# A change to a kernel

A Trainium2 kernel in raw Bass. Each change is traced through the code before it is run; then its result is given, and at the end why.

## The inputs

From the reference program:

~~~python
D_MODEL = 1024
BATCH = 1
SEQ = 256
DEPTH = 2
A_HEAD_DIM = 64
A_Q_HEADS = 8
A_KV_HEADS = 2
WINDOW = 128
ROPE_THETA = 10000.0
B_HEADS = 4
B_HEAD_DIM = 128
B_CONV = 4
B_CHUNK = 64
LRU_WIDTH = D_MODEL
LRU_BLOCKS = 4
LRU_CONV = 4
LRU_C = 8.0
D_FF = 4 * D_MODEL
A_Q_W = A_Q_HEADS * A_HEAD_DIM
A_KV_W = A_KV_HEADS * A_HEAD_DIM
B_W = B_HEADS * B_HEAD_DIM
HYB_SPLITS = (A_Q_W, A_KV_W, A_KV_W, 3 * B_W, B_W, B_HEADS, B_HEADS)
HYB_PROJ = A_Q_W + 2 * A_KV_W + 4 * B_W + 2 * B_HEADS
MIX_W = A_Q_W + B_W
N_HYB = (DEPTH + 1) // 2
N_REC = DEPTH // 2
DN_ALPHA = (2 * DEPTH) ** 0.25
DN_BETA = (8 * DEPTH) ** -0.25
LN_EPS = 1e-5
NORM_EPS = 1e-6
GRID_W = 64
CTX_LEN = 256
D_FF_2 = 4 * D_MODEL
N_MOD = 6
MLA_HEADS = 8
QK_NOPE = 64
QK_ROPE = 32
QK_DIM = QK_NOPE + QK_ROPE
V_DIM = 64
MLA_WIDTH = MLA_HEADS * V_DIM
Q_LORA = 256
KV_LORA = 128
AXIS_DIM = QK_ROPE // 2
Q_BLOCK = 128
SM_SCALE = 1.0 / math.sqrt(QK_DIM)
CONF_WIDTH = 256
CONF_K = 31
SC_WIDTH = 256
SC_K = 3
def setup_inputs(seed=0):
    out = dict(first_inputs(seed))
    for name, value in second_inputs(seed + 1).items():
        if name != "x":
            out[name + "_2"] = value
    return out
def setup_inputs(seed=0):
    import zlib
    import numpy as np
    out = dict(_drawn_inputs(seed))
    spreads = {}
    factors = {'hyb_sinks': 8.0,
     'hyb_a_log': 3.805,
     'hyb_norm_w': 8.0,
     'rec_conv_b': 3.165,
     'rec_b_a': 8.0,
     'rec_b_x': 8.0,
     'g_post_mix_2': 2.843,
     'g_post_mlp_2': 2.924,
     'g_q_2': 8.0,
     'g_kv_2': 3.548,
     'conf_dw_b_2': 7.486,
     'conf_ln_g_2': 4.164,
     'conf_ln_b_2': 8.0,
     'g_branch_2': 2.721}
    for name, (base, spread) in spreads.items():
        noise = np.random.default_rng([zlib.crc32(name.encode()), seed]).standard_normal(out[name].shape)
        drawn = base * np.exp(spread * noise) if base else spread * noise
        out[name] = __import__('jax').numpy.asarray(drawn.astype(out[name].dtype))
    for name, factor in factors.items():
        out[name] = (out[name] * factor).astype(out[name].dtype)
    return out
~~~

## The kernel

This version passes the check below. Parts that the changes do not touch are left out, as marked.

~~~python
import math
import numpy as np
import concourse.bass as bass
from concourse import mybir
F32 = mybir.dt.float32
F32R = mybir.dt.float32r
ALU = mybir.AluOpType
ACT = mybir.ActivationFunctionType
AX = mybir.AxisListType
P = 128
D = 1024
KT = D // P
SEQ = 256
CTX = 256
TB = SEQ + CTX
D_FF = 4096
DEPTH = 2
QUARTERS = D_FF // D
# ... lines 19 to 21 left out
A_DH = 64
A_HEADS = 8
B_HEADS = 4
# ... lines 25 to 28 left out
QK = 96
NOPE = 64
DV = 64
SM_SCALE = 1.0 / math.sqrt(QK)
# ... lines 33 to 35 left out
RAW_SLOTS = 8
SPLIT_SLOTS = 4
LEAD = SPLIT_SLOTS - 1
FIRST = 2
BANKS = 4
HYB_IN = 22
GATES = 4
# ... lines 43 to 57 stand in the diff
        _starts.append(len(UNIT_AT))
        for _ in range(_item):
            STREAM.append(("unit", len(UNIT_AT)))
            UNIT_AT.append(len(STREAM) - 1)
    else:
        MOD_RANGE[_item[0]] = range(len(MOD_AT), len(MOD_AT) + _item[1])
        for _ in range(_item[1]):
# ... lines 65 to 73 stand in the diff
    ("ln1_g", 2 * KT), ("ln1_b", 2 * KT), ("ln2_g", 2 * KT), ("ln2_b", 2 * KT),
    ("cond", 2 * KT), ("b_mod", DEPTH * N_MOD * KT),
    ("g_pre_mix", 2 * KT), ("g_post_mix", 2 * KT), ("g_pre_mlp", 2 * KT), ("g_post_mlp", 2 * KT),
    ("g_q", 4), ("g_kv", 2), ("conf_w", DEPTH * 2 * CONF_K), ("conf_b", 4), ("conf_g", 4), ("conf_beta", 4),
    ("sc_w", DEPTH * 2 * SC_K), ("g_branch", 2 * KT), ("tail", KT * 8),
]
PCOL, _at = {}, 0
for _name, _width in _PARAM_WIDTHS:
# ... lines 82 to 88 stand in the diff
    for name, width in widths:
        out[name] = at
        at += width
    return out, at
SCOL, N_SHARED = _columns(_SHARED)
HCOL, N_HYB = _columns(_HYB)
def program(nc, xT_in, ctxT_in, weights, params_in, shared_in, hyb_in, out):
    psum = nc.alloc_psum_tensor("psum", [P, 8, 512], F32)
    MODBANK = 7
    raw_ring = nc.alloc_sbuf_tensor("raw_ring", [P, RAW_SLOTS, D], F32)
    hi_ring = nc.alloc_sbuf_tensor("hi_ring", [P, SPLIT_SLOTS, D], F32R)
    lo_ring = nc.alloc_sbuf_tensor("lo_ring", [P, SPLIT_SLOTS, D], F32R)
    x = nc.alloc_sbuf_tensor("x", [P, KT, TB], F32)
    X_AT = (nc.sbuf_base + 31) // 32 * 32
    x_hi = nc.alloc_sbuf_tensor("x_hi", [P, KT, TB], F32R)
    x_lo = nc.alloc_sbuf_tensor("x_lo", [P, KT, TB], F32R)
    par = nc.alloc_sbuf_tensor("par", [P, N_PARAMS], F32)
    shared = nc.alloc_sbuf_tensor("shared", [P, N_SHARED], F32)
    ones = nc.alloc_sbuf_tensor("ones", [P, P], F32)
    eps = nc.alloc_sbuf_tensor("eps", [P, 2], F32)
    stat = nc.alloc_sbuf_tensor("stat", [P, TB], F32)
# ... lines 110 to 116 stand in the diff
    nc.alloc_sbuf_tensor("lam_place", [P, 6, KT], F32)
    SOFT_AT = (nc.sbuf_base + 31) // 32 * 32
    nc.alloc_sbuf_tensor("soft_place", [P, 4, 32], F32)
# ... lines 120 to 122 left out
    END = nc.sbuf_usable_end
# ... lines 124 to 167 left out
    h_o = h_gb[:, :, :].rearrange("p a b -> p (a b)").rearrange("p (h t) -> p h t", h=B_HEADS)
# ... lines 169 to 183 left out
    def pcol(name, i=0, n=1):
        return par[:, PCOL[name] + i:PCOL[name] + i + n]
    def hc(name, n=P, i=0):
        return h_const[:, HCOL[name] + i:HCOL[name] + i + n]
    def sc(name, n=P):
        return shared[:, SCOL[name]:SCOL[name] + n]
    ident = sc("ident")
    def bc(ap, n):
        return ap.unsqueeze(1).broadcast_to([P, n, ap.shape[1]])
    def bank(b, n=512):
        return psum[:, b, 0:n]
# ... lines 195 to 199 left out
    hi_ready, lo_ready, unit_done, mod_done = sem("hi_ready"), sem("lo_ready"), sem("unit_done"), sem("mod_done")
    drained = [sem(f"drained{b}") for b in range(BANKS)]
    x_loaded, shared_loaded, par_loaded, hyb_loaded, ctx_loaded = sem("x_loaded"), sem("shared_loaded"), sem("par_loaded"), sem("hyb_loaded"), sem("ctx_loaded")
    consts_set, split_hi, x_ready = sem("consts_set"), sem("split_hi"), sem("x_ready")
    pe_step, act_step, dve_step = sem("pe_step"), sem("act_step"), sem("dve_step")
    flags = {}
    def flag(name):
        if name not in flags:
            flags[name] = sem(name)
        return flags[name]
    class Link:
        def __init__(self, engine, step):
            self.engine, self.step, self.count = engine, step, 0
        def __call__(self, instruction):
            instruction.then_inc(self.step, 1)
            self.count += 1
            self.engine.wait_ge(self.step, self.count)
    now = {"exp": False}
    def exp_set():
        if not now["exp"]:
            nc.scalar.preload_act_table_set("natural_log_exp_and_others")
            now["exp"] = True
# ... lines 222 to 227 stand in the diff
                                hi_ring[:, u % SPLIT_SLOTS, :].bitcast(F32), ALU.subtract).then_inc(lo_ready, 1)
    def next_lo(dve, u):
        if u + LEAD < UNITS and u + LEAD not in AFTER_MODS:
            lo_split(dve, u + LEAD)
    def first_los(dve, u):
        for v in range(u, u + LEAD):
            lo_split(dve, v)
    def unit(pe, u, hi, lo, T, first=None, n=None, turn=None):
        n = u if n is None else n
        turn = u // BANKS if turn is None else turn
        pe.wait_ge(lo_ready, n + 1)
        if u >= BANKS:
            pe.wait_ge(drained[u % BANKS], turn)
        s = u % SPLIT_SLOTS
        for k in range(KT):
            if first:
                first(k)
            w_hi, w_lo = hi_ring[:, s, k * P:(k + 1) * P], lo_ring[:, s, k * P:(k + 1) * P]
            nc.tensor.matmul(bank(u % BANKS, T), w_hi, hi[:, k, 0:T], start=(k == 0), stop=False)
# ... lines 247 to 318 stand in the diff
        return h_small[:, i, a:b]
    def row2(i):
        return h_small[:, i, :].rearrange("p (t h) -> p t h", t=2)
# ... lines 322 to 327 left out
    def hyb_pe(pe):
# ... lines 329 to 335 left out
        for u in range(HYB_IN):
            unit(pe, u, x_hi, x_lo, SEQ, first=(lambda k: pe.wait_ge(x_ready, k + 1)) if u == 0 else None)
            if u == 5:
                pe.wait_ge(hyb_loaded, 16)
                pe.wait_ge(flag("g_ready"), 1)
                nc.tensor.matmul(psum[:, 4, 16:24], hc("tri"), row(G_STEP), start=True, stop=True).then_inc(flag("cumsum"), 1)
# ... lines 342 to 396 left out
        for level in range(1, len(DN_BLOCKS)):
# ... lines 398 to 448 left out
        last.then_inc(flag("o_sums"), 1)
        mods(pe, "o_sums")
        for f in range(2):
# ... lines 452 to 470 left out
            for t in range(4):
                h = f * 4 + t
                b = (h % 2) * A_DH
                o = psum[b:b + A_DH, 5 + h // 4, :].rearrange("p (n w) -> p n w", n=2)[:, (h // 2) % 2, :]
                v = [h_v[:, j, a:a + A_DH] for j in range(2)]
                nc.tensor.matmul(o[:, 0:P], v[0], h_pT[:, t, 0:P], start=True, stop=True)
# ... lines 477 to 490 stand in the diff
        exp_set()
        nc.scalar.activation(row(EXP_A, 0, 4), pcol("a_log", 0, 4), ACT.Exp).then_inc(flag("exp_abs"), 1)
        def silu(i):
            act.wait_ge(flag("conv_done"), i + 1)
            other_set()
            nc.scalar.activation(h_conv[:, i, :], h_conv[:, i, :], ACT.Silu).then_inc(flag("conv_silu"), 1)
# ... lines 497 to 501 left out
        def conv_rstd(n):
# ... lines 503 to 509 left out
            nc.scalar.activation(h_rs[:, :, :], h_rs[:, :, :], ACT.Exp, scale=-0.5).then_inc(flag("banks56_read"), 1)
        pending = []
        for u in range(HYB_IN):
            wait_unit(act, u)
            if u < HYB_TILES:
                nc.scalar.activation(h_pad[:, u, B_TAPS - 1:], bank(u % BANKS, SEQ), ACT.Copy).then_inc(drained[u % BANKS], 1)
                if 1 <= u <= 4:
                    silu(u - 1)
            elif u < 17:
                nc.scalar.activation(h_qk[:, u - 12, :], bank(u % BANKS, SEQ), ACT.Copy).then_inc(drained[u % BANKS], 1)
# ... lines 520 to 554 left out
        nc.scalar.activation(h_AT[:, :, :], cells(5, PAIRS, P), ACT.Copy).then_inc(flag("AT_ready"), 1)
        act.wait_ge(flag("qkT_ps"), 1)
        nc.scalar.activation(h_qkT[:, :, :], cells(3, PAIRS, P), ACT.Copy).then_inc(flag("qkT_ready"), 1)
        for level in range(1, len(DN_BLOCKS)):
            for dst, b, done, ready in ((h_Q, 0, "MT_ps", "MT_ready"), (h_TT, 5, "TT_ps", "TT_ready")):
                for part, half in enumerate(HALVES):
                    act.wait_ge(flag(done), 2 * level + part - 1)
                    nc.scalar.activation(dst[:, half[0]:half[-1] + 1, :], cells(b + part, PAIRS // 2, P), ACT.Copy).then_inc(flag(ready), 1)
        act.wait_ge(flag("u_ps"), 1)
        nc.scalar.activation(h_u[:, :, :], cells(0, PAIRS, P), ACT.Copy).then_inc(flag("u_ready"), 1)
        act.wait_ge(flag("S_ps"), 1)
        nc.scalar.activation(h_S[:, :, :], cells(3, 4, P), ACT.Copy).then_inc(flag("S_ready"), 1)
        act.wait_ge(flag("o_ps"), 1)
        nc.scalar.activation(h_sq[:, :, :], cells(5, 4, SEQ), ACT.Square).then_inc(flag("o_squares"), 1)
        act.wait_ge(flag("o_sums"), 1)
# ... lines 570 to 572 left out
        nc.scalar.activation(h_rs[:, :, :], h_rs[:, :, :], ACT.Exp, scale=-0.5).then_inc(flag("o_rstd"), 1)
        for f in range(2):
            act.wait_ge(flag("a_max"), f + 1)
            for i in range(8):
# ... lines 577 to 579 left out
                nc.scalar.activation(part, part, ACT.Exp, bias=h_soft[:, 1, i:i + 1],
                                     accum_out=h_soft[:, 2, i:i + 1]).then_inc(flag("a_exp"), 1)
            exp_set()
            nc.scalar.activation(h_soft[:, 3, :], h_soft[:, 3, :], ACT.Exp).then_inc(flag("a_exp"), 1)
# ... lines 584 to 591 stand in the diff
        link(nc.vector.memset(ones[:, :], 1.0))
        link(nc.vector.memset(eps[:, 0:1], LN_EPS))
        link(nc.vector.memset(cond[:, :, :], 0.0))
        nc.vector.memset(eps[:, 1:2], EPS).then_inc(consts_set, 1)
# ... lines 596 to 598 left out
        for k in range(KT):
            dve.wait_ge(split_hi, k + 1)
            nc.vector.tensor_tensor(x_lo[:, k, 0:SEQ], x[:, k, 0:SEQ], x_hi[:, k, 0:SEQ].bitcast(F32), ALU.subtract).then_inc(x_ready, 1)
# ... lines 602 to 695 left out
        for part in range(2):
            lower(1, part)
        for level in range(1, len(DN_BLOCKS)):
# ... lines 699 to 703 left out
            for part, half in enumerate(HALVES):
                dve.wait_ge(flag("TMT_ps"), 2 * level + part - 1)
                c = slice(half[0], half[-1] + 1)
                nc.vector.tensor_tensor(h_T[:, c, :], h_T[:, c, :], cells(2 + part, PAIRS // 2, P), ALU.subtract).then_inc(flag("T_ready"), 1)
# ... lines 708 to 714 left out
        nc.vector.tensor_tensor(h_vn[:, :, :], h_u[:, B_HEADS:, :], cells(4, 4, P), ALU.subtract).then_inc(flag("vn_ready"), 1)
# ... lines 716 to 718 left out
        nc.vector.tensor_tensor(h_o, cells(5, 4, SEQ), h_rs[:, :, :], ALU.mult).then_inc(flag("o_read"), 1)
        dve.wait_ge(flag("o_read"), 1)
        wait_drained(dve, HYB_IN - 1)
        nc.vector.scalar_tensor_tensor(h_o, h_o, pcol("norm_w"), h_z[:, :, :], ALU.mult, ALU.mult).then_inc(flag("o_gated"), 1)
        next_mods(dve, "o_sums")
        for f in range(2):
# ... lines 725 to 730 left out
            link(nc.vector.tensor_reduce(h_soft[:, 0, 4:8], h_p[:, :, P:3 * P], AX.X, ALU.max))
            two = lambda i: h_soft[:, i, :].rearrange("p (b t) -> p b t", b=2)
# ... lines 733 to 738 stand in the diff
            link(nc.vector.reciprocal(h_soft[:, 0, :], h_soft[:, 4, :]))
            for b, part in enumerate((h_p[:, :, 0:P], h_p[:, :, P:3 * P])):
                by = h_soft[:, 0, 4 * b:4 * b + 4].unsqueeze(2).broadcast_to([P, 4, part.shape[2]])
# ... lines 742 to 754 stand in the diff
            k = u - U_HOUT
            wait_unit(dve, u)
# ... lines 757 to 768 left out
    def norm_pe(pe, n, T, mean=None):
# ... lines 770 to 781 left out
    def norm_rstd_act(act, link, n, T, e):
# ... lines 783 to 786 left out
        nc.scalar.activation(rstd[:, 0:T], stat[:, 0:T], ACT.Exp, scale=-0.5).then_inc(flag("norm_rstd"), 1)
    def squares_act(act, n, T, src, name, at, place=None):
        for k in range(KT):
            act.wait_ge(flag(name), at + k + 1)
            nc.scalar.activation(sq[:, k, 0:T], src[:, k, 0:T], ACT.Square).then_inc(flag("norm_sq"), 1)
        if place:
            next_mods_act(act, place)
    def split_act(act, s, T, src, place=None):
# ... lines 795 to 802 stand in the diff
    def layer_norm_dve(dve, link, n, ln, g, b, s, ahead):
        T = SEQ
# ... lines 805 to 807 left out
        if ahead is not None:
            first_los(dve, ahead)
        dve.wait_ge(flag("norm_rstd"), n + 1)
        for k in range(KT):
# ... lines 812 to 816 left out
            else:
                last.then_inc(flag("normed_f32"), 1)
# ... lines 819 to 824 left out
    def modulated_dve(dve, link, n, T, l, part, s):
        dve.wait_ge(flag("norm_rstd"), n + 1)
        for k in range(KT):
# ... lines 828 to 831 left out
            last.then_inc(flag("normed_f32"), 1)
# ... lines 833 to 843 left out
    def mlp_pe(pe, m, base, T, s):
        with pe.Fori(0, QUARTERS) as i:
            turn = lambda u: i * 4 + u // BANKS
# ... lines 847 to 849 left out
            for j in range(KT):
                u = base + KT + j
                unit(pe, u, hid_hi, hid_lo, T,
                     first=(lambda k: pe.wait_ge(flag("hidden_ready"), i * KT + (KT * QUARTERS * m + k + 1))) if j == 0 else None,
                     n=i * 16 + u, turn=turn(u))
    def mlp_act(act, m, base, T):
        with act.Fori(0, QUARTERS) as i:
            for j in range(KT):
                u = base + j
                turn = i * 4 + u // BANKS
# ... lines 860 to 865 left out
    def mlp_dve(dve, m, base, T):
        for i in range(QUARTERS):
            first = base + 2 * KT * i
# ... lines 869 to 893 left out
    def rec_pe(pe, s):
# ... lines 895 to 897 left out
        for b in range(GATES):
# ... lines 899 to 904 left out
            for g, dst in enumerate((bank(u % BANKS), bank(4 + b % 2))):
                for m in range(2):
                    o = dst[:, m * SEQ:(m + 1) * SEQ]
                    for k in range(2):
                        c = (g * 4 + m * 2 + k) * P
                        w_hi, w_lo = hi_ring[:, u % SPLIT_SLOTS, c:c + P], lo_ring[:, u % SPLIT_SLOTS, c:c + P]
# ... lines 911 to 968 left out
    def rec_dve(dve, link, s):
# ... lines 970 to 979 left out
        def lo(k):
# ... lines 981 to 1017 left out
            nc.vector.tensor_tensor(r_q[:, k, :], r_q[:, k, :], r_gate[:, k, :], ALU.mult).then_inc(flag("normed_f32"), 1)
# ... lines 1019 to 1039 left out
    c_att_sq = Region(c_Q_at, END)("c_att_sq", [P, 4, TB])
# ... lines 1041 to 1045 left out
    c_o = r("c_o", [P, 4, TB])
# ... lines 1047 to 1078 left out
    def l2_pe(pe, L):
        l, T, S = L.l, L.T, L.S
# ... lines 1081 to 1089 left out
                nc.tensor.matmul(psum[0:QK, 6, 0:SEQ], sc("rot2")[0:QK, 0:QK], c_kr[0:QK, 0:SEQ], start=True,
                                 stop=True).then_inc(flag("kr_rot"), 1)
# ... lines 1092 to 1098 left out
        def place(j):
# ... lines 1100 to 1106 left out
        for h in range(HEADS):
            o = place(job + h)[0:NOPE, 0:TB]
            w_hi, w_lo = (ring[:, s, h * NOPE:(h + 1) * NOPE] for ring in (hi_ring, lo_ring))
# ... lines 1110 to 1112 left out
        for t in range(4):
            o = place(job + HEADS + t)
            c = slice(t * P, (t + 1) * P)
            w_hi, w_lo = (ring[:, s, 512:1024] for ring in (hi_ring, lo_ring))
# ... lines 1117 to 1119 left out
        for half in range(2):
# ... lines 1121 to 1124 left out
            for h in range(4):
                o = place(job + HEADS + 4 + 4 * half + h)[0:QK, 0:T]
                for k in range(2):
                    c = (2 * h + k) * QK
                    w_hi, w_lo = hi_ring[:, s, c:c + QK], lo_ring[:, s, c:c + QK]
# ... lines 1130 to 1137 left out
                last = nc.tensor.matmul(psum[0:QK, 4 + 2 * g + h // 2, (h % 2) * SEQ:(h % 2 + 1) * SEQ], sc("rot2")[0:QK, 0:QK],
                                        c_Q[0:QK, 4 * g + h, 0:SEQ], start=True, stop=True)
# ... lines 1140 to 1144 left out
        def scores(i):
            st, h = L.heads[i]
            first, n = keys(st)
# ... lines 1148 to 1164 left out
        def out_of(i):
            st, h = L.heads[i]
            first, n = keys(st)
# ... lines 1168 to 1178 left out
        def branch_pe(step):
# ... lines 1180 to 1192 left out
            if step == "rstd":
                pe.wait_ge(flag("branch_sq"), 3 * l + 2)
                pe.wait_ge(flag("branch_rstd"), 2 * l + 1)
# ... lines 1196 to 1200 left out
        for i in range(len(L.heads)):
# ... lines 1202 to 1204 left out
            if i + 2 < len(L.heads):
                scores(i + 2)
            if i:
                out_of(i - 1)
# ... lines 1209 to 1220 stand in the diff
        l, T, S = L.l, L.T, L.S
        for j, name in enumerate(ORDER):
            u = L.base + j
            i = int(name[1]) if name[1] in "01" else 0
            if j in (KV_SUM + 1, Q_SUM + 1):
# ... lines 1226 to 1233 left out
                nc.scalar.activation(rstd[:, 0:W], stat[:, 0:W], ACT.Exp, scale=-0.5).then_inc(flag("kvq_rstd"), 1)
# ... lines 1235 to 1246 left out
        wait_unit(act, L.base + L2_IN - 1)
        act.wait_ge(flag("kvq_normed"), 3 * l + 1)
        nc.scalar.activation(c_kh[:, :], c_kv[:, :], ACT.Copy).then_inc(flag("kvq_hi"), 1)
# ... lines 1250 to 1269 left out
        def exp(i):
# ... lines 1271 to 1274 left out
            for b in range(2):
                c = slice(2 * i + b, 2 * i + b + 1)
                exp_set()
                nc.scalar.activation(c_p[:, i % 2, b, 0:n * P], psum[:, 2 * (i % 2) + b, 0:n * P], ACT.Exp, bias=c_soft[:, 1, c],
                                     scale=SM_SCALE, accum_out=c_soft[:, 2, c]).then_inc(flag("p_exp"), 1)
        def branch_act(step):
# ... lines 1281 to 1287 left out
            if step in ("rstd", "last"):
# ... lines 1289 to 1292 left out
                nc.scalar.activation(rstd[:, 0:T], stat[:, 0:T], ACT.Exp, scale=-0.5).then_inc(flag("branch_rstd"), 1)
            if step == "rstd":
# ... lines 1295 to 1298 left out
                nc.scalar.activation(c_rstd[:, 0:T], c_stat[:, 0:T], ACT.Exp, scale=-0.5).then_inc(flag("sc_rstd"), 1)
            if step == "silu":
                for i in range(2):
                    act.wait_ge(flag("conf_scaled"), 2 * l + i + 1)
                    other_set()
                    link(nc.scalar.activation(c_conf[:, i, 0:T], c_conf[:, i, 0:T], ACT.Silu, scale=pcol("conf_g", 2 * l + i),
                                              bias=pcol("conf_beta", 2 * l + i)))
# ... lines 1306 to 1309 left out
        for i in range(len(L.heads)):
# ... lines 1311 to 1313 left out
            act.wait_ge(flag("pT_ps"), L.at + i + 1)
            if i >= 2:
                act.wait_ge(flag("o_head"), L.at + i - 1)
            nc.scalar.activation(c_pT[:, i % 2, 0:n * SEQ], cells(4, 8, P)[:, 0:2 * n, :].rearrange("p a b -> p (a b)"),
                                 ACT.Copy).then_inc(flag("pT_ready"), 1)
            if i + 2 < len(L.heads):
                exp(i + 2)
# ... lines 1321 to 1336 stand in the diff
            wait_unit(act, u)
            nc.scalar.activation(y[:, k, 0:T], bank(u % BANKS, T), ACT.Copy).then_inc(flag("y_ready"), 1)
# ... lines 1339 to 1342 left out
    def merged(k, T):
        return c_o[:, k, 0:T] if k < 4 else (c_conf[:, k - 4, 0:T] if k < 6 else c_sc[:, k - 6, 0:T])
    tap_done = []
    def l2_dve(dve, link, L):
        l, T, S = L.l, L.T, L.S
# ... lines 1348 to 1353 left out
        def split(ap):
            return ap.rearrange("p (s t) -> p s t", s=S)
        R = slice(NOPE, QK)
        cos2, sin2 = sc("cos2", SEQ)[R, :], sc("sin2", SEQ)[R, :]
# ... lines 1358 to 1445 left out
                nc.vector.tensor_copy(c_o[:, h // 2, st * SEQ:(st + 1) * SEQ], bank(6, SEQ)).then_inc(flag("o_heads_read"), 1)
        def branch_dve(step):
# ... lines 1448 to 1457 left out
            if step == "silu":
# ... lines 1459 to 1462 left out
                for i in range(2):
                    nc.vector.scalar_tensor_tensor(c_sc[:, i, 0:T], c_sc[:, i, 0:T], pcol("g_branch", KT * l + 6 + i), c_rstd[:, 0:T],
                                                   ALU.mult, ALU.mult).then_inc(flag("branch_normed"), 1)
            if step == "last":
                dve.wait_ge(flag("branch_rstd"), 2 * l + 2)
                for i in range(2):
                    nc.vector.scalar_tensor_tensor(c_conf[:, i, 0:T], c_conf[:, i, 0:T], pcol("g_branch", KT * l + 4 + i), rstd[:, 0:T],
                                                   ALU.mult, ALU.mult).then_inc(flag("branch_normed"), 1)
# ... lines 1471 to 1485 left out
        for i in range(len(L.heads)):
            if i in L.hooks:
                branch_dve(L.hooks[i])
            if i + 1 < len(L.heads):
                normalised(i + 1)
            if i + 2 < len(L.heads):
                top(i + 2)
            pair_out(i - 1)
            do_taps(L.taps)
# ... lines 1495 to 1512 stand in the diff
            next_lo(dve, u)
    def coef_dve(dve, link, l):
        n = N_MOD * KT
        c = coef[:, l].rearrange("p m k s -> p (m k) s")
        sums = mod_sums[:, 2 * n * l:2 * n * (l + 1)].rearrange("p (m s) -> p m s", s=2)
        link(nc.vector.tensor_tensor(c, sums, pcol("b_mod", n * l, n).unsqueeze(2).broadcast_to([P, n, 2]), ALU.add))
        for part, g in ((1, "g_pre_mix"), (4, "g_pre_mlp")):
            gain = pcol(g, KT * l, KT).unsqueeze(2).broadcast_to([P, KT, 2])
            link(nc.vector.scalar_tensor_tensor(coef[:, l, part], coef[:, l, part], 1.0, gain, ALU.add, ALU.mult))
        for part, g in ((2, "g_post_mix"), (5, "g_post_mlp")):
            gain = pcol(g, KT * l, KT).unsqueeze(2).broadcast_to([P, KT, 2])
            link(nc.vector.tensor_tensor(coef[:, l, part], coef[:, l, part], gain, ALU.mult))
    LAYERS = [Layer(l) for l in range(DEPTH)]
    with nc.Block() as block:
        @block.sync
        def _(sp):
            def first_turn(a, b):
                for s in range(a, b):
                    sp.dma_start(raw_ring[:, s, :], weights[s]).then_inc(raw_loaded[s], 16)
# ... lines 1532 to 1553 left out
        def _(pool):
            for u in range(UNITS):
                slot, turn = UNIT_AT[u] % RAW_SLOTS, UNIT_AT[u] // RAW_SLOTS
                pool.wait_ge(raw_loaded[slot], 16 * turn + 16)
                if u >= SPLIT_SLOTS:
                    pool.wait_ge(unit_done, u - SPLIT_SLOTS + 1)
                nc.gpsimd.tensor_scalar(hi_ring[:, u % SPLIT_SLOTS, :], raw_ring[:, slot, :], 1.0, 0.0, ALU.mult, ALU.add).then_inc(hi_ready, 1)
        @block.scalar
        def _(act):
# ... lines 1563 to 1580 left out
            for L in LAYERS:
                squares_act(act, L.norm, TB, x, "x_updated", L.updated - KT)
                norm_rstd_act(act, link, L.norm, TB, 1)
                split_act(act, L.split, TB, y, None if L.l else "pre_mix")
                l2_act(act, link, L)
# ... lines 1586 to 1592 stand in the diff
                    wait_drained(act, base + MLP_UNITS - KT + k)
                    nc.scalar.activation(sq[:, k, 0:L.T], y[:, k, 0:L.T], ACT.Square).then_inc(flag("norm_sq"), 1)
                norm_rstd_act(act, link, L.norm + 3, L.T, 1)
        @block.vector
        def _(dve):
# ... lines 1598 to 1606 left out
            mlp_dve(dve, 1, U_MLP2, SEQ)
            layer_norm_dve(dve, link, 3, 3, "ln2_g", "ln2_b", None, None)
            for L in LAYERS:
                if L.l == 0:
                    first_los(dve, U_L2)
                modulated_dve(dve, link, L.norm, TB, L.l, 0, L.split)
# ... lines 1613 to 1625 stand in the diff
                gated_dve(dve, link, L.norm + 3, L.T, L.l, 5)
        @block.tensor
        def _(pe):
            hyb_pe(pe)
            norm_pe(pe, 0, SEQ, (0, U_HOUT))
            mlp_pe(pe, 0, U_MLP1, SEQ, 0)
            norm_pe(pe, 1, SEQ, (1, U_MLP1 + MLP_UNITS - KT))
            rec_pe(pe, 1)
            norm_pe(pe, 2, SEQ, (2, U_ROUT))
            mlp_pe(pe, 1, U_MLP2, SEQ, 3)
            norm_pe(pe, 3, SEQ, (3, U_MLP2 + MLP_UNITS - KT))
            for L in LAYERS:
# ... lines 1638 to 1648 stand in the diff
    return np.asarray(v).reshape(-1, P).T
def _unit(w, rows, cols):
    part = w[rows, :][:, cols]
    return part.reshape(-1, P, part.shape[1]).transpose(1, 0, 2).reshape(P, -1)
def _column_units(w, start, count, rows=slice(0, D)):
# ... lines 1654 to 1662 left out
def _weight_stream(i):
# ... lines 1664 to 1667 left out
    for t in range(4):
        heads = np.concatenate([w[:, t * A_DH:(t + 1) * A_DH], w[:, (t + 4) * A_DH:(t + 5) * A_DH]], axis=1)
# ... lines 1670 to 1680 left out
    for l in range(DEPTH):
        w = i["w_in_2"][l]
        conf, sc = 416, 928
# ... lines 1684 to 1694 left out
        for half in range(2):
# ... lines 1696 to 1709 left out
    both = lambda name: np.concatenate([_tiles(i[name][l]) for l in range(DEPTH)], axis=1)
# ... lines 1711 to 1717 left out
        "cond": np.stack([_tiles(i["c_2"][0]), _tiles(i["c_ctx_2"])], axis=2).reshape(P, -1),
# ... lines 1719 to 1728 left out
    return np.ascontiguousarray(np.concatenate([p[name] for name, _ in _PARAM_WIDTHS], axis=1))
def _constants():
    f = np.float32
    a = np.arange(P)
    half = A_DH // 2
# ... lines 1734 to 1736 left out
    for to in range(P):
# ... lines 1738 to 1753 left out
    cos2, sin2, rot2 = np.ones((P, SEQ), f), np.zeros((P, SEQ), f), np.zeros((P, P), f)
    for d in range(QK - NOPE):
        pos = (t // 64 if d < axis else t % 64).astype(f)
        angle = (pos * inv[d % (axis // 2)]).astype(f)
        cos2[NOPE + d], sin2[NOPE + d] = np.cos(angle), np.sin(angle)
        if d % axis < axis // 2:
# ... lines 1760 to 1766 stand in the diff
def _features_first(a):
    return np.ascontiguousarray(a.T.reshape(KT, P, -1).transpose(1, 0, 2))
def layout(inputs):
    i = {name: np.asarray(v) for name, v in inputs.items()}
# ... lines 1771 to 1783 left out
~~~

## The check

Each version is built for the chip and then run in the instruction-level simulator with its race detector on. The run must end, and the outputs must be finite and agree with the reference within bounds. A version can fail by a data race, a semaphore race, a deadlock, NaN or inf, wrong values, a read of memory that it has not written, or a refusal by the build. The simulator fills memory that was never written with NaN and refuses most reads of bytes that still belong to an earlier tile.

## Change 1, to the kernel above

~~~diff
--- before.py
+++ after.py
@@ -43,15 +43,14 @@
 L2_IN = 14
 MLP_UNITS = 2 * KT * QUARTERS
 MOD_UNITS = DEPTH * N_MOD * KT
-_CHAIN = [("v_tok", 2), ("gram", 2), ("qk", 1), ("AT", 2)]
-_CHAIN += [(f"{part}{level}", 1 if part == "MT" else 2) for level in range(1, 7) for part in ("MT", "TMT")]
-_CHAIN += [("wT", 2), ("S", 1), ("wS", 2), ("o", 3), ("o_sums", 4), ("scores0", 3), ("probs0", 1), ("scores1", 3), ("probs1", 1),
-           ("merge", 3)]
+_CHAIN = [("v_tok", 2), ("gram", 2), ("qk", 0), ("AT", 6)]
+_CHAIN += [(f"{part}{level}", 1) for level in range(1, 7) for part in ("MT", "TMT")]
+_CHAIN += [("wT", 1), ("S", 1), ("wS", 1), ("o", 1), ("o_sums", 6), ("scores0", 7), ("probs0", 1), ("scores1", 7), ("probs1", 1)]
 _NORM = lambda n: [(f"mean{n}", 2), (f"norm{n}", 4)]
-_STREAM = [HYB_IN] + _CHAIN + [KT] + _NORM(0) + [MLP_UNITS] + _NORM(1) + [KT, GATES, ("gates", 4), KT, ("scan", 8), KT] + _NORM(2)
+_STREAM = [HYB_IN] + _CHAIN + [KT] + _NORM(0) + [MLP_UNITS] + _NORM(1) + [KT, GATES, ("gates", 6), KT, ("scan", 10), KT] + _NORM(2)
 _STREAM += [MLP_UNITS] + _NORM(3)
 L2_UNITS = L2_IN + 3 + KT + MLP_UNITS
-_STREAM += [("pre_mix", 6), L2_IN + 3 + KT, ("pre_mlp", 6), MLP_UNITS, L2_UNITS]
+_STREAM += [("pre_mix", 8), L2_IN + 3 + KT, MLP_UNITS, L2_UNITS]
 UNIT_AT, MOD_AT, STREAM, MOD_RANGE, _starts = [], [], [], {}, []
 for _item in _STREAM:
     if isinstance(_item, int):
@@ -65,9 +64,14 @@
             STREAM.append(("mod", len(MOD_AT)))
             MOD_AT.append(len(STREAM) - 1)
 U_HYB, U_HOUT, U_MLP1, U_REC, U_GATES, U_RGELU, U_ROUT, U_MLP2, U_L2, U_MLP3 = _starts[:10]
-AFTER_MODS = {u + i for u in (U_HOUT, U_MLP1, U_REC, U_ROUT, U_MLP2, U_L2, U_MLP3) for i in range(LEAD)}
+AFTER_MODS = {u + i for u in (U_HOUT, U_MLP1, U_REC, U_ROUT, U_MLP2, U_L2) for i in range(LEAD)}
 UNITS = len(UNIT_AT)
 assert len(MOD_AT) == MOD_UNITS
+BATCHES = [14, 10, 12, 12]
+BATCH_AT = [sum(BATCHES[:b]) for b in range(len(BATCHES) + 1)]
+WIDE = max(BATCHES)
+COND_AT = 2 * (WIDE - 1)
+assert 2 * BATCH_AT[-1] == MOD_UNITS
 _PARAM_WIDTHS = [
     ("hyb_conv", 12 * B_TAPS), ("norm_w", 1), ("sinks", A_HEADS), ("a_log", B_HEADS), ("dt_bias", B_HEADS),
     ("rec_conv", KT * B_TAPS), ("rec_conv_b", KT), ("b_a", KT), ("b_x", KT), ("lam", KT),
@@ -82,7 +86,7 @@
     PCOL[_name] = _at
     _at += _width
 N_PARAMS = _at
-_SHARED = [("ident", P), ("rot2", P), ("cos2", SEQ), ("sin2", SEQ), ("fold", 2)]
+_SHARED = [("ident", P), ("rot2", P), ("cos2", SEQ), ("sin2", SEQ), ("fold", 2 * WIDE)]
 _HYB = [("rot1", P), ("tri", P), ("incl", P), ("low1", P), ("up", 7 * P), ("cos1", SEQ), ("sin1", SEQ), ("window", 2 * P)]
 def _columns(widths):
     at, out = 0, {}
@@ -110,7 +114,7 @@
     rstd = nc.alloc_sbuf_tensor("rstd", [P, TB], F32)
     normed = nc.alloc_sbuf_tensor("normed", [P, 2, TB], F32)
     coef = nc.alloc_sbuf_tensor("coef", [P, DEPTH, N_MOD, KT, 2], F32)
-    cond = nc.alloc_sbuf_tensor("cond", [P, KT, 32], F32)
+    cond = nc.alloc_sbuf_tensor("cond", [P, KT, COND_AT + 32], F32)
     mod_rows = nc.alloc_sbuf_tensor("mod_rows", [P, 2 * P], F32)
     mod_sums = nc.alloc_sbuf_tensor("mod_sums", [P, 2 * MOD_UNITS], F32)
     LAM_AT = (nc.sbuf_base + 31) // 32 * 32
@@ -222,6 +226,7 @@
     def other_set():
         now["exp"] = False
     HYB_TILES = 12
+    LATE_FIRST = [4, 5, 6, 7, 0, 1, 2, 3]
     def lo_split(dve, u):
         dve.wait_ge(hi_ready, u + 1)
         nc.vector.tensor_tensor(lo_ring[:, u % SPLIT_SLOTS, :], raw_ring[:, UNIT_AT[u] % RAW_SLOTS, :],
@@ -247,72 +252,73 @@
             nc.tensor.matmul(bank(u % BANKS, T), w_hi, lo[:, k, 0:T], start=False, stop=False)
             last = nc.tensor.matmul(bank(u % BANKS, T), w_lo, hi[:, k, 0:T], start=False, stop=(k == KT - 1))
         last.then_inc(unit_done, 1)
-    def first_units(pe, u, hi, lo, T, first, n=None, turn=lambda u: u // BANKS):
+    def first_units(pe, u, hi, lo, T, first, n=None, turn=lambda u: u // BANKS, order=range(KT)):
         n = u if n is None else n
         pe.wait_ge(lo_ready, n + FIRST)
         for v in range(u, u + FIRST):
             pe.wait_ge(drained[v % BANKS], turn(v))
-        for k in range(KT):
+        for k in order:
             first(k)
             for v in range(u, u + FIRST):
                 s = v % SPLIT_SLOTS
                 w_hi, w_lo = hi_ring[:, s, k * P:(k + 1) * P], lo_ring[:, s, k * P:(k + 1) * P]
-                nc.tensor.matmul(bank(v % BANKS, T), w_hi, hi[:, k, 0:T], start=(k == 0), stop=False)
+                nc.tensor.matmul(bank(v % BANKS, T), w_hi, hi[:, k, 0:T], start=(k == order[0]), stop=False)
                 nc.tensor.matmul(bank(v % BANKS, T), w_hi, lo[:, k, 0:T], start=False, stop=False)
-                last = nc.tensor.matmul(bank(v % BANKS, T), w_lo, hi[:, k, 0:T], start=False, stop=(k == KT - 1))
-                if k == KT - 1:
+                last = nc.tensor.matmul(bank(v % BANKS, T), w_lo, hi[:, k, 0:T], start=False, stop=(k == order[-1]))
+                if k == order[-1]:
                     last.then_inc(unit_done, 1)
     def wait_unit(engine, u, n=None):
         engine.wait_ge(unit_done, (u if n is None else n) + 1)
     def wait_drained(engine, u, turn=None):
         engine.wait_ge(drained[u % BANKS], (u // BANKS if turn is None else turn) + 1)
     ROWS_AT, SUMS_AT = 0, 2 * P
-    SUMS_PLACES = ["merge", "pre_mix", "pre_mlp"]
-    SUMS_TAKEN = [0] + [MOD_RANGE[place][-1] // 2 + 1 for place in SUMS_PLACES]
-    def turn_group(pe, g):
-        pe.wait_ge(flag("rows_read"), g + 1)
+    SUMS_TAKEN = [0, 2, 4]
+    def turned_at(b, j):
+        c = SUMS_AT + 4 * BATCH_AT[b] + 2 * BATCHES[b] * j
+        return slice(c, c + 2 * BATCHES[b])
+    def turn_batch(pe, b):
+        pe.wait_ge(flag("rows_read"), b + 1)
         for j in range(2):
-            c = SUMS_AT + 4 * g + 2 * j
-            last = nc.tensor.matmul(psum[:, MODBANK, c:c + 2], mod_rows[:, j * P:(j + 1) * P], sc("fold", 2), start=True, stop=True)
-        last.then_inc(flag("group_turned"), 1)
+            last = nc.tensor.matmul(psum[:, MODBANK, turned_at(b, j)], mod_rows[:, j * P:(j + 1) * P], sc("fold", 2 * BATCHES[b]),
+                                    start=True, stop=True)
+        last.then_inc(flag("batch_turned"), 1)
     def mods(pe, place):
         for m in MOD_RANGE[place]:
             g, half = divmod(m, 2)
+            b = max(b for b in range(len(BATCHES)) if BATCH_AT[b] <= g)
+            i = g - BATCH_AT[b]
             slot, turn = MOD_AT[m] % RAW_SLOTS, MOD_AT[m] // RAW_SLOTS
             pe.wait_ge(raw_loaded[slot], 16 * turn + 16)
-            if half == 0 and g:
-                pe.wait_ge(flag("rows_read"), g)
-            if half == 0 and g in SUMS_TAKEN[1:]:
-                pe.wait_ge(flag("sums_taken"), SUMS_TAKEN.index(g))
+            if half == 0 and i == 0 and b in SUMS_TAKEN[1:]:
+                pe.wait_ge(flag("sums_taken"), SUMS_TAKEN.index(b))
+            elif half == 0 and i == 0 and b:
+                turn_batch(pe, b - 1)
             for k in range(4):
                 q = 4 * half + k
-                last = nc.tensor.matmul(psum[32 * k:32 * k + 32, MODBANK, ROWS_AT:ROWS_AT + 2 * P], cond[:, q, :],
-                                        raw_ring[:, slot, 2 * k * P:2 * (k + 1) * P], start=(half == 0), stop=(half == 1))
+                last = nc.tensor.matmul(psum[32 * k:32 * k + 32, MODBANK, ROWS_AT:ROWS_AT + 2 * P],
+                                        cond[:, q, COND_AT - 2 * i:COND_AT - 2 * i + 32], raw_ring[:, slot, 2 * k * P:2 * (k + 1) * P],
+                                        start=(half == 0 and i == 0), stop=(half == 1 and i == BATCHES[b] - 1))
             last.then_inc(mod_done, 1)
-            if half and g not in SUMS_TAKEN:
-                turn_group(pe, g - 1)
-        if place in SUMS_PLACES:
-            turn_group(pe, MOD_RANGE[place][-1] // 2)
+    def batch_ends(place):
+        return [b for b in range(len(BATCHES)) if 2 * BATCH_AT[b + 1] - 1 in MOD_RANGE[place]]
     def next_mods(dve, place):
-        for m in MOD_RANGE[place]:
-            g, half = divmod(m, 2)
-            if half:
-                rows_wait(dve, g)
-                nc.vector.tensor_copy(mod_rows[:, :], psum[:, MODBANK, ROWS_AT:ROWS_AT + 2 * P]).then_inc(flag("rows_read"), 1)
-    def next_mods_act(act, place, part=None):
-        for m in (MOD_RANGE[place] if part is None else MOD_RANGE[place][part]):
-            g, half = divmod(m, 2)
-            if half:
-                rows_wait(act, g)
-                nc.scalar.activation(mod_rows[:, :], psum[:, MODBANK, ROWS_AT:ROWS_AT + 2 * P], ACT.Copy).then_inc(flag("rows_read"), 1)
-    def rows_wait(engine, g):
-        engine.wait_ge(mod_done, 2 * g + 2)
-        if g:
-            engine.wait_ge(flag("group_turned"), g)
+        for b in batch_ends(place):
+            dve.wait_ge(mod_done, 2 * BATCH_AT[b + 1])
+            if b:
+                dve.wait_ge(flag("batch_turned"), b)
+            nc.vector.tensor_copy(mod_rows[:, :], psum[:, MODBANK, ROWS_AT:ROWS_AT + 2 * P]).then_inc(flag("rows_read"), 1)
+    def next_mods_act(act, place):
+        for b in batch_ends(place):
+            act.wait_ge(mod_done, 2 * BATCH_AT[b + 1])
+            act.wait_ge(flag("batch_turned"), b)
+            nc.scalar.activation(mod_rows[:, :], psum[:, MODBANK, ROWS_AT:ROWS_AT + 2 * P], ACT.Copy).then_inc(flag("rows_read"), 1)
     def take_sums(dve, n):
-        a, b = SUMS_TAKEN[n], SUMS_TAKEN[n + 1]
-        dve.wait_ge(flag("group_turned"), b)
-        nc.vector.tensor_copy(mod_sums[:, 4 * a:4 * b], psum[:, MODBANK, SUMS_AT + 4 * a:SUMS_AT + 4 * b]).then_inc(flag("sums_taken"), 1)
+        for b in range(SUMS_TAKEN[n], SUMS_TAKEN[n + 1]):
+            dve.wait_ge(flag("batch_turned"), b + 1)
+            to = mod_sums[:, 4 * BATCH_AT[b]:4 * BATCH_AT[b + 1]].rearrange("p (g j s) -> p j g s", j=2, s=2)
+            for j in range(2):
+                last = nc.vector.tensor_copy(to[:, j], psum[:, MODBANK, turned_at(b, j)].rearrange("p (g s) -> p g s", s=2))
+        last.then_inc(flag("sums_taken"), 1)
         dve.wait_ge(flag("sums_taken"), n + 1)
     BETA, ABS, EXP_ABS, NEG, S1, S2, POLY, RELU_A, G_STEP, EXP_A, G, EXP_G, TAIL, BETA_G, TMP, A_IN = range(16)
     def row(i, a=0, b=PAIRS):
@@ -477,14 +483,15 @@
                 nc.tensor.matmul(o[:, P:SEQ], v[0], h_pT[:, t, P:2 * P], start=True, stop=False)
                 last = nc.tensor.matmul(o[:, P:SEQ], v[1], h_pT[:, t, 2 * P:3 * P], start=False, stop=True)
             last.then_inc(flag("a_out_ps"), 1)
-        mods(pe, "merge")
-        for u in range(U_HOUT, U_HOUT + KT):
-            unit(pe, u, x_hi, x_lo, SEQ, first=(lambda k: pe.wait_ge(flag("merged"), 2)) if u == U_HOUT else None)
+        first_units(pe, U_HOUT, x_hi, x_lo, SEQ, lambda k: pe.wait_ge(flag("merged"), 1 if k >= 4 else 2), order=LATE_FIRST)
+        turn_batch(pe, 1)
+        for u in range(U_HOUT + FIRST, U_HOUT + KT):
+            unit(pe, u, x_hi, x_lo, SEQ)
     def hyb_act(act, link):
         act.wait_ge(consts_set, 1)
         act.wait_ge(par_loaded, 16)
         other_set()
-        nc.scalar.activation(cond[:, :, 0:2], pcol("cond", 0, 2 * KT).rearrange("p (k s) -> p k s", s=2), ACT.Silu).then_inc(flag("cond_set"), 1)
+        nc.scalar.activation(cond[:, :, COND_AT:COND_AT + 2], pcol("cond", 0, 2 * KT).rearrange("p (k s) -> p k s", s=2), ACT.Silu).then_inc(flag("cond_set"), 1)
         act.wait_ge(x_loaded, 16)
         for k in range(KT):
             nc.scalar.activation(x_hi[:, k, 0:SEQ], x[:, k, 0:SEQ], ACT.Copy).then_inc(split_hi, 1)
@@ -584,8 +591,9 @@
             act.wait_ge(flag("a_pT_ps"), f + 1)
             nc.scalar.activation(h_pT[:, :, :].rearrange("p t c -> p (t c)").rearrange("p (j c) -> p j c", c=P), cells(2, 12, P),
                                  ACT.Copy).then_inc(flag("a_pT_ready"), 1)
-        act.wait_ge(flag("o_gated"), 1)
-        nc.scalar.activation(x_hi[:, 4:8, 0:SEQ], h_o, ACT.Copy).then_inc(flag("merged_hi"), 1)
+            if f == 0:
+                act.wait_ge(flag("o_gated"), 1)
+                nc.scalar.activation(x_hi[:, 4:8, 0:SEQ], h_o, ACT.Copy).then_inc(flag("merged_hi"), 1)
         act.wait_ge(flag("a_out_ps"), 2)
         nc.scalar.activation(x_hi[:, 0:4, 0:SEQ], cells(5, 4, SEQ), ACT.Copy).then_inc(flag("merged_hi"), 1)
     def hyb_dve(dve, link):
@@ -733,6 +741,9 @@
             link(nc.vector.tensor_tensor(two(0), two(0), bc(sinks, 2), ALU.max))
             nc.vector.tensor_tensor(two(3), bc(sinks, 2), two(0), ALU.subtract)
             nc.vector.tensor_scalar(h_soft[:, 1, :], h_soft[:, 0, :], -1.0, None, ALU.mult).then_inc(flag("a_max"), 1)
+            if f:
+                dve.wait_ge(flag("merged_hi"), 1)
+                nc.vector.tensor_tensor(x_lo[:, 4:8, 0:SEQ], h_o, x_hi[:, 4:8, 0:SEQ].bitcast(F32), ALU.subtract).then_inc(flag("merged"), 1)
             next_mods(dve, f"scores{f}")
             dve.wait_ge(flag("a_exp"), 9 * (f + 1))
             link(nc.vector.tensor_tensor(h_soft[:, 4, :], h_soft[:, 2, :], h_soft[:, 3, :], ALU.add))
@@ -742,13 +753,10 @@
                 last = nc.vector.tensor_tensor(part, part, by, ALU.mult)
             last.then_inc(flag("a_probs"), 1)
             next_mods(dve, f"probs{f}")
-        dve.wait_ge(flag("merged_hi"), 1)
-        nc.vector.tensor_tensor(x_lo[:, 4:8, 0:SEQ], h_o, x_hi[:, 4:8, 0:SEQ].bitcast(F32), ALU.subtract).then_inc(flag("merged"), 1)
+        first_los(dve, U_HOUT)
         dve.wait_ge(flag("merged_hi"), 2)
         nc.vector.tensor_tensor(x_lo[:, 0:4, 0:SEQ], cells(5, 4, SEQ), x_hi[:, 0:4, 0:SEQ].bitcast(F32),
                                 ALU.subtract).then_inc(flag("merged"), 1)
-        next_mods(dve, "merge")
-        first_los(dve, U_HOUT)
         take_sums(dve, 0)
         coef_dve(dve, link, 0)
         for u in range(U_HOUT, U_HOUT + KT):
@@ -795,8 +803,8 @@
         for k in range(KT):
             act.wait_ge(flag("normed_f32"), KT * s + k + 1)
             nc.scalar.activation(x_hi[:, k, 0:T], src[:, k, 0:T], ACT.Copy).then_inc(split_hi, 1)
-            if place and 2 * k + 2 <= len(MOD_RANGE[place]):
-                next_mods_act(act, place, slice(2 * k, 2 * k + 2))
+        if place:
+            next_mods_act(act, place)
     def split_dve(dve, s, k, T, src):
         dve.wait_ge(split_hi, KT * (s + 1) + k + 1)
         nc.vector.tensor_tensor(x_lo[:, k, 0:T], src[:, k, 0:T], x_hi[:, k, 0:T].bitcast(F32), ALU.subtract).then_inc(x_ready, 1)
@@ -1209,12 +1217,13 @@
         out_of(len(L.heads) - 1)
         if len(L.heads) in L.hooks:
             branch_pe(L.hooks[len(L.heads)])
+        pe.wait_ge(flag("branch_rstd"), 2 * l + 2)
         for i in range(4):
             pe.wait_ge(flag("attn_sq"), 4 * l + i + 1)
-            last = nc.tensor.matmul(bank(6, T), ones[:, :], c_att_sq[:, i, 0:T], start=(i == 0), stop=(i == 3))
+            last = nc.tensor.matmul(bank(7, T), ones[:, :], c_att_sq[:, i, 0:T], start=(i == 0), stop=(i == 3))
         last.then_inc(flag("attn_sum"), 1)
         out = L.base + L2_IN + 3
-        first_units(pe, out, x_hi, x_lo, T, lambda k: pe.wait_ge(x_ready, KT * (L.split + 2) + k + 1))
+        first_units(pe, out, x_hi, x_lo, T, lambda k: pe.wait_ge(x_ready, KT * (L.split + 2) + LATE_FIRST.index(k) + 1), order=LATE_FIRST)
         for u in range(out + FIRST, out + KT):
             unit(pe, u, x_hi, x_lo, T)
     def l2_act(act, link, L):
@@ -1321,16 +1330,20 @@
         if len(L.heads) in L.hooks:
             branch_act(L.hooks[len(L.heads)])
         for i in range(4):
-            act.wait_ge(flag("o_heads_read"), (L.at + len(L.heads)) // 2)
+            act.wait_ge(flag("o_heads_read"), (L.at + len(L.heads)) // 2 - 3 + i)
             nc.scalar.activation(c_att_sq[:, i, 0:T], c_o[:, i, 0:T], ACT.Square).then_inc(flag("attn_sq"), 1)
+        act.wait_ge(flag("branch_normed"), 4 * (l + 1))
+        for k in LATE_FIRST[0:2]:
+            nc.scalar.activation(x_hi[:, k, 0:T], merged(k, T), ACT.Copy).then_inc(split_hi, 1)
         act.wait_ge(flag("attn_sum"), l + 1)
-        act.wait_ge(flag("branch_normed"), 4 * (l + 1))
         exp_set()
-        link(nc.scalar.activation(stat[:, 0:T], bank(6, T), ACT.Ln, bias=eps[:, 1:2], scale=1.0 / (4 * P)))
+        link(nc.scalar.activation(stat[:, 0:T], bank(7, T), ACT.Ln, bias=eps[:, 1:2], scale=1.0 / (4 * P)))
         exp_set()
         nc.scalar.activation(rstd[:, 0:T], stat[:, 0:T], ACT.Exp, scale=-0.5).then_inc(flag("attn_rstd"), 1)
-        for k in range(KT):
-            act.wait_ge(flag("normed_f32"), KT * (L.split + 1) + k + 1)
+        for k in LATE_FIRST[2:4]:
+            nc.scalar.activation(x_hi[:, k, 0:T], merged(k, T), ACT.Copy).then_inc(split_hi, 1)
+        for i, k in enumerate(LATE_FIRST[4:]):
+            act.wait_ge(flag("normed_f32"), KT * (L.split + 1) + i + 1)
             nc.scalar.activation(x_hi[:, k, 0:T], merged(k, T), ACT.Copy).then_inc(split_hi, 1)
         for k in range(KT):
             u = L.base + L2_IN + 3 + k
@@ -1495,18 +1508,22 @@
         pair_out(len(L.heads) - 1)
         if len(L.heads) in L.hooks:
             branch_dve(L.hooks[len(L.heads)])
+        dve.wait_ge(flag("branch_normed"), 4 * (l + 1))
+        for i, k in enumerate(LATE_FIRST[:4]):
+            dve.wait_ge(split_hi, KT * (L.split + 2) + i + 1)
+            nc.vector.tensor_tensor(x_lo[:, k, 0:T], merged(k, T), x_hi[:, k, 0:T].bitcast(F32), ALU.subtract).then_inc(x_ready, 1)
         dve.wait_ge(flag("attn_rstd"), l + 1)
+        def attn_lo(k):
+            dve.wait_ge(split_hi, KT * (L.split + 2) + 4 + k + 1)
+            nc.vector.tensor_tensor(x_lo[:, k, 0:T], c_o[:, k, 0:T], x_hi[:, k, 0:T].bitcast(F32), ALU.subtract).then_inc(x_ready, 1)
         for k in range(4):
             nc.vector.scalar_tensor_tensor(c_o[:, k, 0:T], c_o[:, k, 0:T], pcol("g_branch", KT * l + k), rstd[:, 0:T], ALU.mult,
                                            ALU.mult).then_inc(flag("normed_f32"), 1)
-        for k in range(4):
-            split_dve(dve, L.split + 1, k, T, c_o)
-        dve.wait_ge(flag("branch_normed"), 4 * (l + 1))
+            if k:
+                attn_lo(k - 1)
+        attn_lo(3)
         for k in range(4, KT):
             dve.sem_inc(flag("normed_f32"), 1)
-        for k in range(4, KT):
-            dve.wait_ge(split_hi, KT * (L.split + 2) + k + 1)
-            nc.vector.tensor_tensor(x_lo[:, k, 0:T], merged(k, T), x_hi[:, k, 0:T].bitcast(F32), ALU.subtract).then_inc(x_ready, 1)
         for k in range(KT):
             u = L.base + L2_IN + 3 + k
             wait_unit(dve, u)
@@ -1586,7 +1603,7 @@
                 norm_rstd_act(act, link, L.norm + 1, L.T, 1)
                 squares_act(act, L.norm + 2, L.T, x, "x_updated", L.updated)
                 norm_rstd_act(act, link, L.norm + 2, L.T, 1)
-                split_act(act, L.split + 2, L.T, y, None if L.l else "pre_mlp")
+                split_act(act, L.split + 2, L.T, y)
                 base = L.base + L2_IN + 3 + KT
                 mlp_act(act, 2 + L.l, base, L.T)
                 for k in range(KT):
@@ -1613,13 +1630,10 @@
                 if L.l == 0:
                     take_sums(dve, 1)
                 l2_dve(dve, link, L)
+                if L.l == 0:
+                    coef_dve(dve, link, 1)
                 gated_dve(dve, link, L.norm + 1, L.T, L.l, 2)
-                if L.l == 0:
-                    first_los(dve, U_MLP3)
                 modulated_dve(dve, link, L.norm + 2, L.T, L.l, 3, L.split + 2)
-                if L.l == 0:
-                    take_sums(dve, 2)
-                    coef_dve(dve, link, 1)
                 dve.wait_ge(x_ready, KT * (L.split + 4))
                 link(nc.vector.memset(y[:, :, 0:L.T], 0.0))
                 mlp_dve(dve, 2 + L.l, L.base + L2_IN + 3 + KT, L.T)
@@ -1638,11 +1652,10 @@
                 norm_pe(pe, L.norm, TB)
                 if L.l == 0:
                     mods(pe, "pre_mix")
+                    turn_batch(pe, 3)
                 l2_pe(pe, L)
                 norm_pe(pe, L.norm + 1, L.T)
                 norm_pe(pe, L.norm + 2, L.T)
-                if L.l == 0:
-                    mods(pe, "pre_mlp")
                 mlp_pe(pe, 2 + L.l, L.base + L2_IN + 3 + KT, L.T, L.split + 2)
                 norm_pe(pe, L.norm + 3, L.T)
 def _tiles(v):
@@ -1760,7 +1773,7 @@
             rot2[NOPE + d + axis // 2, NOPE + d] = -1
         else:
             rot2[NOPE + d - axis // 2, NOPE + d] = 1
-    fold = (a[:, None] % 32 == np.arange(2)[None, :]).astype(f)
+    fold = (a[:, None] % 32 == np.arange(2 * WIDE)[None, :]).astype(f)
     shared = {"ident": np.eye(P, dtype=f), "rot2": rot2, "cos2": cos2, "sin2": sin2, "fold": fold}
     pack = lambda d, widths: np.ascontiguousarray(np.concatenate([d[n] for n, _ in widths], axis=1).astype(f))
     return pack(shared, _SHARED), pack(hyb, _HYB)
~~~

### Trace

1. Hunks in order.
- Stream: mods per place change; "qk" 0, "merge" and "pre_mlp" gone, "pre_mix" 8; U_MLP3 leaves AFTER_MODS.
- BATCHES = [14, 10, 12, 12]; `fold` has 28 columns; `cond` is 58 wide, data at column 26.
- `first_units` takes an `order`.
- Mods accumulate a whole batch in bank 7 columns 0-255. `turn_batch` writes columns 256 and up, `next_mods*` copies rows once per batch, and `take_sums` copies per batch.
- hyb: `first_units` for U_HOUT with `turn_batch(pe, 1)` behind it; merged halves 4-7 move earlier; `first_los(U_HOUT)` moves.
- split_act: one `next_mods_act` after the loop.
- l2: the attention sum moves from bank 6 to bank 7; late-first order; finer `o_heads_read` waits.
- `coef_dve(1)` moves to after l2_dve; `turn_batch(pe, 3)` follows "pre_mix".

2. Do the mods total 96? 2+2+0+6 = 10; twelve level entries give 22; wT, S, wS and o give 26; o_sums 32; scores0 39; probs0 40; scores1 47; probs1 48. Norms add 24, gates 6, scan 10 and pre_mix 8: 96. The assert `len(MOD_AT) == MOD_UNITS` holds, and BATCH_AT is 0, 14, 24, 36, 48.

3. Where do batches end? Last mods are m = 27, 47, 71, 95. o_sums holds 26-31, probs1 holds 47, scan holds 66-75, pre_mix holds 88-95. `batch_ends` therefore gives b = 0, 1, 2, 3 at those places. The engine that serves "scan" is in lines left out.

4. Is the packing right? For i = 0 the slice is cond 26:58, data in columns 0 and 1 of 32. For i = 13 it is 0:32, data in columns 26 and 27. The other columns are zero from the memset, so each group adds only to its own two rows. `start` is set on the first mod of the batch and `stop` on the last. The fold then sums p % 32 over four quadrants into 28 columns. Sum columns end at 256 + 4*48 = 448, inside 512.

5. Does a turn's start flag destroy a row accumulation? The Trainium skill (PSUM) says a first matmul clears the written bits of the whole bank on its quadrants. `turn_batch(b-1)` runs before the first mod of batch b, turn 1 follows probs1, and turn 3 follows m = 95. No accumulation is open at those points. Other bank 7 users between places, if any, are in lines left out.

6. Can PE hang at m = 28 in o_sums? It enters `turn_batch(pe, 0)` and waits rows_read 1. DVE's copy waits mod_done 28, after `o_gated`, which needs o_rstd. ACT gets o_sums from `last.then_inc(flag("o_sums"), 1)`, placed before `mods(pe, "o_sums")`. No cycle. At m = 48, b = 2 is in SUMS_TAKEN and PE waits sums_taken 1.

7. U_HOUT: order 4..7, 0..3, with merged 1 then 2. DVE increments merged for 4:8 in f = 1, and merged_hi 1 is given by ACT after f = 0. `first_los(U_HOUT)` follows the probs1 mods, whose raw slots are by then consumed. Start uses `order[0]`, stop `order[-1]`. Sound.

8. What orders `take_sums(0)` against PE? The old code waited once, for the last group's turn, before reading bank 7. Now:
`for b in range(SUMS_TAKEN[n], SUMS_TAKEN[n + 1]): dve.wait_ge(flag("batch_turned"), b + 1)`
For n = 0, b = 0, the wait is batch_turned >= 1, true since o_sums. DVE then reads bank 7 columns 256:284 and 284:312 on all partitions. PE meanwhile runs `first_units` and `turn_batch(pe, 1)`, which waits only rows_read 2, met at probs1. Its writes go to columns 312:352 of the same bank and partitions. Does merged 2 order them? It precedes both DVE copies, so it releases PE without covering them. Nothing makes turn 1 wait for the b = 0 copies, and nothing makes those copies wait for turn 1. On likely timing 24 matmuls lie between, so the accesses may not coincide, but they are unordered.

9. And `take_sums(1)`? For b = 2 the wait is batch_turned 3, met in "scan" at m = 72. On DVE it follows `modulated_dve`, which ends with the low halves. On ACT `split_act` ends with x_hi of k = 7, then waits mod_done 96 and copies bank 7 rows 0-255. PE runs pre_mix mods into bank 7 and then `turn_batch(pe, 3)` after rows_read 4. DVE's first two copies of bank 7 (columns 352:376 and 376:400) wait for neither mod_done 96, nor rows_read 4, nor batch_turned 4. So they are unordered with the later pre_mix matmuls, with ACT's row copy, and with turn 3.

10. Are these close in time? After ACT's last split, DVE does one [128, 512] subtraction while ACT may copy 256 columns of bank 7 and PE turns two blocks; DVE's reads of bank 7 come next. The windows nearly touch or overlap.

11. Do disjoint columns excuse it? The Trainium skill (PSUM) states that two different engines on one bank and 32-partition quadrant collide even at disjoint columns, reads against reads included, and that guarding must be by bank and quadrant. DVE's copies here span every quadrant. The suspicion stands.

12. Remaining places. The attention sum in bank 7 waits `branch_rstd` 2l+2, and in layer 0 DVE's sums were taken before l2_dve. split_hi and x_ready counts stay 8 per split, and `LATE_FIRST.index(k) + 1` matches the writers' order. `o_heads_read` total-3+i fits if heads run pairwise in order; the list is left out. Dropping U_MLP3 from AFTER_MODS restores `next_lo` for those units. `cond` grows by 832 bytes and `fold` by 104; the total cannot be formed.

13. Weighing: arithmetic and waits for values are consistent. The fault is the per-batch wait in `take_sums`, which lets DVE read bank 7 while PE writes it (met first at `take_sums(0)`, most acutely at `take_sums(1)`, with ACT too). The forecast is a data race by PSUM bank conflict; the doubt is whether the detector sees the unordered pair.

Verdict before the run: it fails with a data race (chance of passing: 24 in 100).

### Result

The version failed with a data race.

~~~text
PsumBankConflict: PSUM bank conflict (core 0): PE WRITE(psum) and the earlier DVE READ(psum) both use PSUM bank 7, partitions 0-31, and nothing orders them: the earlier instruction is DVE instruction #218 and engine PE is only synchronized with DVE instructions through #216.
Prior Instruction I-4069 : DVE TensorCopy out=[dt.float32@mod_sums_set+2:[[192, 128], [4, 14], [1, 2]]] in=[dt.float32@psum_set+3868:[[4096, 128], [1, 28]]] 
Current Instruction I-8356 :  PE Matmult wait:S[rows_read]>=2 out=[dt.float32@psum_set+3896:[[4096, 128], [1, 20]]] in=[dt.float32@shared_set+768:[[796, 128], [1, 20]], dt.float32@mod_rows_set:[[256, 128], [1, 128]]] start_tensor_calc=True stop_tensor_calc=True tile_size=(128, 128) tile_position=(0, 0) 
~~~

## Trying a fix

Step 8 found it: the PE Matmult waiting rows_read >= 2 is turn_batch(pe, 1); the earlier DVE TensorCopy, I-4069, is batch 0's second copy in take_sums(0), in bank 7. take_sums must first await its last batch's turn, which also covers step 9's take_sums(1).

~~~diff
--- before.py
+++ after.py
@@ -314,6 +314,6 @@
             nc.scalar.activation(mod_rows[:, :], psum[:, MODBANK, ROWS_AT:ROWS_AT + 2 * P], ACT.Copy).then_inc(flag("rows_read"), 1)
     def take_sums(dve, n):
+        dve.wait_ge(flag("batch_turned"), SUMS_TAKEN[n + 1])
         for b in range(SUMS_TAKEN[n], SUMS_TAKEN[n + 1]):
-            dve.wait_ge(flag("batch_turned"), b + 1)
             to = mod_sums[:, 4 * BATCH_AT[b]:4 * BATCH_AT[b + 1]].rearrange("p (g j s) -> p j g s", j=2, s=2)
             for j in range(2):
~~~

Counts 2 and 4 put every DVE copy after turns 1 and 3, and the count 4 also after ACT's row copy through rows_read 4. PE reaches turn 1 with merged 2 and the low halves already issued by DVE, and turn 3 before l2_pe, so no cycle appears. Sums_taken 1 still guards batch 2. The remaining risk is a later fault that the first one hid, in the layer 2 reordering or at places left out. Chance of passing: 73 in 100.

The patched version passed the check.

The run confirms that the build, the counts and the race detector accept the patched version, which was not run on a chip. The patch cures the fault: each group of copies follows its last turn, at count 2, then 4. It gives up the copying of batch 0 before turn 1, and of batch 2 before turn 3. The one edit also covers `take_sums(1)`; that half had no run of its own.

## Why change 1 failed

The rule is that of the Trainium skill's PSUM page: two engines are kept apart by bank × quadrant, not by column. The earlier kernel was protected by `dve.wait_ge(flag("group_turned"), b)`, which waited for the last group's turn before the one copy.

On a chip, not run, the skill page says overlapping accesses raise `PSUM_COLLISION` and return wrong reads; here 24 matmuls probably separate this pair, but no wait guarantees it.

The trace in hindsight. The forecast was right. Steps 8 and 11 decided it and hold, and the message settles the doubt left in step 13: the detector sees the unordered pair.

The failing run stopped before the second place, `take_sums(1)` in step 9. In the patched version the wait for `batch_turned` 4 follows turn 3, which follows mod 95 and ACT's row copy.

Step 10's timing is a guess. Steps 3, 5 and 12 left points on omitted lines; the patched version's pass settles those for the check.

To carry over. When one wait for the last of several PSUM writes is split into a wait per piece, check whether the writer's next piece goes to the same bank and quadrants. Disjoint columns do not separate two engines there; either the reader waits for the last write or the writer waits for the read.
